# A change to a kernel

A Trainium2 kernel in Tile for eight cores. Each change is traced through the code before it is run; then its result is given, and at the end why.

## The inputs

From the reference program:

~~~python
D_MODEL = 1024
BATCH = 1
SEQ = 1024
DEPTH = 1
D_MIX = D_MODEL
D_POOL = D_MIX // 2
D_CONV = D_MIX - D_POOL
POOL_WINDOWS = (2, 4, 8, 16)
N_POOL_GROUPS = len(POOL_WINDOWS)
POOL_GROUP = D_POOL // N_POOL_GROUPS
CONV_WIDTH = 31
N_CONV_HEADS = 4
CONV_HEAD = D_CONV // N_CONV_HEADS
D_IN = D_POOL + 2 * D_CONV
N_GROUPS = 4
EXPERTS_PER_GROUP = 8
N_EXPERTS = N_GROUPS * EXPERTS_PER_GROUP
TOP_K_FINE = 2
D_EXPERT = D_MODEL // 2
MOE_BLOCK = 128
D_PLE = 256
LN_EPS = 1e-5
DN_ALPHA = (2 * DEPTH) ** 0.25
DN_BETA = (8 * DEPTH) ** -0.25
kernel_name = "hybrid_pool_conv_hmoe_deepnorm"
_drawn_inputs = setup_float32
def setup_float32(seed: int = 0) -> dict:
    key = jax.random.key(0)
    k = jax.random.split(key, 26)
    f32 = jnp.float32
    nrm = lambda kk, shape, s: jax.random.normal(kk, shape, f32) * s
    L = DEPTH
    return {
        "x": nrm(k[0], (BATCH, SEQ, D_MODEL), 1.0),
        "p": nrm(k[1], (DEPTH, BATCH, SEQ, D_PLE), 1.0),
        "w_in": nrm(k[2], (L, D_MODEL, D_IN), D_MODEL ** -0.5),
        "w_pool_mix": nrm(k[3], (L, N_POOL_GROUPS, POOL_GROUP, POOL_GROUP), POOL_GROUP ** -0.5),
        "pool_scale": 1.0 + nrm(k[4], (L, D_POOL), 0.1),
        "w_dw": nrm(k[5], (L, CONV_WIDTH, D_CONV), CONV_WIDTH ** -0.5),
        "b_dw": nrm(k[6], (L, D_CONV), 0.01),
        "conv_ln_g": 1.0 + nrm(k[7], (L, D_CONV), 0.05),
        "conv_ln_b": nrm(k[8], (L, D_CONV), 0.01),
        "w_out": nrm(k[9], (L, D_MIX, D_MODEL), D_MIX ** -0.5 * DN_BETA),
        "ln1_g": 1.0 + nrm(k[10], (L, D_MODEL), 0.05),
        "ln1_b": nrm(k[11], (L, D_MODEL), 0.01),
        "w_coarse": nrm(k[12], (L, D_MODEL, N_GROUPS), D_MODEL ** -0.5),
        "b_coarse": nrm(k[13], (L, N_GROUPS), 0.01),
        "w_fine": nrm(k[14], (L, D_MODEL, N_EXPERTS), D_MODEL ** -0.5),
        "b_fine": nrm(k[15], (L, N_EXPERTS), 0.01),
        "w_gate": nrm(k[16], (L, N_EXPERTS, D_MODEL, D_EXPERT), D_MODEL ** -0.5),
        "w_up": nrm(k[17], (L, N_EXPERTS, D_MODEL, D_EXPERT), D_MODEL ** -0.5),
        "w_down": nrm(k[18], (L, N_EXPERTS, D_EXPERT, D_MODEL), D_EXPERT ** -0.5 * DN_BETA),
        "ln2_g": 1.0 + nrm(k[19], (L, D_MODEL), 0.05),
        "ln2_b": nrm(k[20], (L, D_MODEL), 0.01),
        "w_ple_proj": nrm(k[21], (L, D_PLE, D_MODEL), D_PLE ** -0.5 * DN_BETA),
        "w_ple_gate": nrm(k[22], (L, D_MODEL, D_MODEL), D_MODEL ** -0.5),
        "ln3_g": 1.0 + nrm(k[23], (L, D_MODEL), 0.05),
        "ln3_b": nrm(k[24], (L, D_MODEL), 0.01),
    }
def setup_float32(seed=0):
    import zlib
    import numpy as np
    out = dict(_drawn_inputs(seed))
    spreads = {}
    factors = {'b_dw': 8.0,
     'conv_ln_g': 3.51,
     'conv_ln_b': 23.682,
     'ln1_b': 4.179,
     'b_coarse': 25.034,
     'b_fine': 25.139,
     'ln2_b': 6.087,
     'ln3_b': 5.698}
    for name, (base, spread) in spreads.items():
        noise = np.random.default_rng([zlib.crc32(name.encode()), seed]).standard_normal(out[name].shape)
        drawn = base * np.exp(spread * noise) if base else spread * noise
        out[name] = __import__('jax').numpy.asarray(drawn.astype(out[name].dtype))
    for name, factor in factors.items():
        out[name] = (out[name] * factor).astype(out[name].dtype)
    return out
def setup_inputs():
    return {k: jnp.asarray(v).astype(jnp.bfloat16) for k, v in setup_float32(0).items()}
~~~

## The kernel

This version passes the check below. Parts that the changes do not touch are left out, as marked.

~~~python
import concourse.bass as bass
import concourse.tile as tile
from concourse import mybir
from concourse.libnrt import CoreAddress, logical_to_physical_core_id
from concourse.replica_groups import get_dma_mask_from_physical
BF = mybir.dt.bfloat16
F32 = mybir.dt.float32
I32 = mybir.dt.int32
U32 = mybir.dt.uint32
ACT = mybir.ActivationFunctionType
ALU = mybir.AluOpType
AX = mybir.AxisListType
ALPHA = 2.0 ** 0.25
EPS = 1e-5
NC = 8
T = 128
HALO = 30
XW = T + HALO
BLK = 16
GROUPS = [list(range(8))]
ARMS = 512
def input_shard_spec():
    return {"p": (None, None, ("core_a", "core_b", "hbm"), None)}
def kernel(tc, ins, outs):
# ... lines 25 to 30 left out
    with sb_cm as sb, ps_cm as ps:
        def T_(shape, dt, name, tag=None, bufs=1):
            return sb.tile(shape, dt, name=name, tag=tag or name, bufs=bufs)
        def PA(shape, dt, name):
            return ps.tile(shape, dt, name=name, tag="A", bufs=4)
        def PC(name):
            return ps.tile([128, 512], F32, name=name, tag="C", bufs=4)
        sync_dep = mybir.DependencyInfo(mybir.DependencyClass.Sync, mybir.DependencyReason.DATA)
        chain = []
        def bulk(out, in_, depth=2, after=None):
            i = nc.sync.dma_start(out=out, in_=in_)
            if len(chain) >= depth:
                tc.add_manual_dep(i.ins, chain[-depth].ins.name, sync_dep, reason="bulk load depth")
            if after is not None:
                tc.add_manual_dep(i.ins, after.ins.name, sync_dep, reason="bulk load gate")
            chain.append(i)
            return i
        E = mybir.EngineType
        FIXED = {E.PE, E.DVE, E.Activation, E.Pool, E.SP}
        ms = tc.manual_schedule(engines=FIXED)
        ms.__enter__()
        w_in = ins["w_in"][0]
        win = [T_([128, 8, 512], BF, f"win{j}", tag=f"w3{j}") for j in range(3)]
        def load_win(j, h, eng=None):
            src = w_in[h * 512:(h + 1) * 512, j * 512:(j + 1) * 512].rearrange("(k p) c -> p k c", p=128)
            dst = win[j][:, 4 * h:4 * h + 4]
            if eng is not None:
                eng.dma_start(out=dst, in_=src)
            else:
                nc.sync.dma_start(out=dst, in_=src)
        wdw = T_([31, 512], BF, "wdw", tag="dw")
        nc.scalar.dma_start(out=wdw[:], in_=ins["w_dw"][0])
        load_win(2, 0, nc.scalar)
        pidu = T_([128, 1], U32, "pidu")
        nc.scalar.dma_start(out=pidu[:], in_=nc.partition_id_tensor[0:1, 0:1].partition_broadcast(128))
        RW = 2 * 1024
        rows = T_([1, RW + 512 + 36], BF, "rows", tag="YR")
        nc.scalar.dma_start(out=rows[:, RW:RW + 512], in_=ins["b_dw"][:, :])
        pid = nc.sync.partition_id()
        x_sb = T_([T, 1024], BF, "x_sb", tag="a2")
        xh_sb = T_([HALO, 1024], BF, "xh_sb", tag="b2")
        x2 = ins["x"][0]
        nc.sync.dma_start(out=x_sb[:], in_=x2[bass.ds(pid * T, T), :])
        hoff = (pid + 7) % 8
        nc.sync.dma_start(out=xh_sb[:], in_=x2[bass.ds(hoff * T + (T - HALO), HALO), :])
        load_win(2, 1)
        load_win(1, 0)
        load_win(1, 1)
        vec = T_([12, 128], BF, "vec")
        r = 0
        for nm in ("conv_ln_g", "conv_ln_b", "pool_scale"):
            nc.sync.dma_start(out=vec[r:r + 4, :], in_=ins[nm][0].rearrange("(r c) -> r c", c=128))
            r += 4
        load_win(0, 0)
        load_win(0, 1)
        wpm = T_([128, 4, 128], BF, "wpm")
        nc.sync.dma_start(out=wpm[:], in_=ins["w_pool_mix"][0].rearrange("g c d -> c g d"))
        wout = T_([128, 8, 1024], BF, "wout", tag="RC")
        w_out = ins["w_out"][0].rearrange("(k p) c -> p k c", p=128)
        bulk(wout[:, 0:4], w_out[:, 0:4])
        bulk(wout[:, 4:8], w_out[:, 4:8])
        wg, wu, wd = [], [], []
        def load_expert(le, after=None, part=(0, 1, 2)):
            for j, (lst, nm, k) in enumerate(((wg, "w_gate", 8), (wu, "w_up", 8), (wd, "w_down", 4))):
                if j not in part:
                    continue
                dst = T_([128, k, 4096 // k], BF, f"e{le}{j}", tag=f"w{le}{j}")
                lst.append(dst)
                sv = ins[nm][0][bass.ds(pid + 8 * le, 1)].rearrange("o (k p) c -> p (o k) c", p=128)
                for h in range(2):
                    kk = slice(h * k // 2, (h + 1) * k // 2)
                    bulk(dst[:, kk], sv[:, kk], depth=4, after=after)
        load_expert(0)
        load_expert(1, part=(0, 1))
        vec2 = T_([16, 128], BF, "vec2")
        for i, nm in enumerate(("ln2_g", "ln2_b")):
# ... lines 107 to 121 left out
        def load_small(n):
            for o, i in small[:n]:
                nc.gpsimd.dma_start(out=o, in_=i)
            del small[:n]
        ident = T_([128, 128], BF, "ident")
        g.memset(ident[:], 1.0)
        g.affine_select(out=ident[:], in_=ident[:], pattern=[[-1, 128]], compare_op=ALU.is_equal, fill=0.0, base=0, channel_multiplier=1)
        ones = T_([1, 128], BF, "ones")
# ... lines 130 to 133 left out
        v.tensor_scalar(aI[:, 0], ident[:], ALPHA, None, ALU.mult)
        v.scalar_tensor_tensor(out=aI[:, 1], in0=ident[:], scalar=ALPHA, in1=aI[:, 0], op0=ALU.mult, op1=ALU.subtract)
        mhalf = T_([128, 1], F32, "mhalf")
        v.memset(mhalf[:], -0.5)
        dum = T_([128, 1], F32, "dum")
        s.activation(dum[:], mhalf[:], ACT.Silu)
        def warm(n):
            wz = PA([128, 4, 128], F32, "wz")
            for _ in range(n):
                t.matmul(wz[:], lhsT=ident[:], rhs=ident[:].unsqueeze(1).to_broadcast([128, 4, 128]), start=True, stop=True)
        cum = T_([128, 128], BF, "cum")
        g.memset(cum[:], 1.0)
        g.affine_select(out=cum[:], in_=cum[:], pattern=[[1, 128]], compare_op=ALU.is_gt, fill=0.0, base=0, channel_multiplier=-1)
# ... lines 147 to 150 left out
        invc = T_([128, 4, 128], F32, "invc", tag="sg", bufs=2)
        def rsqrt(dst, var):
            v.tensor_scalar(dst, var, EPS, None, ALU.add)
            g.tensor_tensor(dst, dst, mhalf[:], ALU.pow)
        warm(4)
        wdwT = T_([128, 4, 31], BF, "wdwT")
        pw = PA([128, 4, 32], BF, "pw")
        for m in range(4):
            t.transpose(pw[:, m, 0:31], wdw[:, m * 128:(m + 1) * 128], ident[0:31, 0:31])
        v.tensor_scalar(wdwT[:], pw[:, :, 0:31], 0.5, None, ALU.mult)
        warm(5)
        diag = [T_([128, 31, 128], BF, f"diag{m}", tag=f"RB{m}") for m in range(4)]
        def diag_pool(m, k0, k1):
            g.affine_select(out=diag[m][:, k0:k1], in_=wdwT[:, m, k0:k1].unsqueeze(2).to_broadcast([128, k1 - k0, 128]),
                            pattern=[[0, k1 - k0], [-1, 128]], compare_op=ALU.is_equal, fill=0.0, base=0, channel_multiplier=1)
        def diag_dve(m, k0, k1):
            v.tensor_tensor(diag[m][:, k0:k1], ident[:].unsqueeze(1).to_broadcast([128, k1 - k0, 128]),
                            wdwT[:, m, k0:k1].unsqueeze(2).to_broadcast([128, k1 - k0, 128]), ALU.mult)
# ... lines 169 to 190 left out
        iot = T_([128, 32], F32, "iot")
# ... lines 192 to 202 left out
        def zmm(j):
            pz = [PA([128, XW], F32, f"pz{m}") for m in range(4)]
            for h in range(2):
                for m in range(4):
                    for k in range(4 * h, 4 * h + 4):
                        t.matmul(pz[m][:], lhsT=win[j][:, k, m * 128:(m + 1) * 128], rhs=xT[:, k, :], start=(k == 0), stop=(k == 7))
            return pz
        pm = [PC("pm0"), PC("pm1")]
# ... lines 211 to 224 left out
        rs = T_([128, 4], F32, "rs")
        xh = T_([128, 4, 128], BF, "xh", tag="aT", bufs=2)
        catT = T_([128, 8, 128], BF, "catT", tag="i2")
        vcol = T_([128, 12], F32, "vcol")
        vcol2 = T_([128, 16], F32, "vcol2")
        sa = T_([128, 4, XW], F32, "sa", tag="f2")
        sall = T_([128, 6, XW], F32, "sall", tag="B2")
        s4, s8, s16 = sall[:, 0:3], sall[:, 3:5], sall[:, 5:6]
        pl = T_([128, 4, 128], F32, "pl", tag="sg", bufs=2)
        plb = T_([128, 4, 128], BF, "plb", tag="aT", bufs=2)
        def conv(m):
            pcs[m] = PC("pc")
            for k in range(31):
                t.matmul(pcs[m][:, 0:128], lhsT=uT[:, m, k:k + 128], rhs=diag[m][:, k], start=(k == 0), stop=False)
            t.matmul(pcs[m][:, 0:128], lhsT=ones[:], rhs=rows[:, RW + m * 128:RW + (m + 1) * 128], start=False, stop=True)
        def head_stats(m):
            v.bn_stats(st6[:, m], pcs[m][:, 0:128])
            v.bn_aggr(mv[:, m], st6[:, m])
            rsqrt(rs[:, m:m + 1], mv[:, m, 1:2])
        def head_apply(m):
            v.tensor_scalar(xh[:, m], pcs[m][:, 0:128], mv[:, m, 0:1], rs[:, m:m + 1], ALU.subtract, ALU.mult)
        def head_out(m):
            pt = PA([128, 128], BF, "pt")
            t.transpose(pt[:], xh[:, m], ident[:])
            s.activation(catT[:, 4 + m], pt[:], ACT.Silu, scale=vcol[:, m:m + 1], bias=vcol[:, 4 + m:5 + m])
        def mixmm(k, ns=(0, 1)):
            for n in ns:
                t.matmul(pm[n][:], lhsT=catT[:, k, :], rhs=wout[:, k, n * 512:(n + 1) * 512], start=False, stop=(k == 7))
        conv(0)
        pv = PA([128, 12], BF, "pv")
        t.transpose(pv[:], vec[:], ident[0:12, 0:12])
        v.tensor_copy(vcol[:], pv[:])
        pz = zmm(0)
        for m in range(4):
            s.copy(up[:, m], pz[m][:])
        head_stats(0)
        head_apply(0)
# ... lines 262 to 269 left out
        for i, src in enumerate((sa[:, 0], s4[:, 0], s8[:, 0], s16[:, 0])):
# ... lines 271 to 276 left out
        conv(3)
        pp = PA([128, 4, 128], F32, "pp")
        for i in range(4):
            t.matmul(pp[:, i], lhsT=wpm[:, i], rhs=plb[:, i], start=True, stop=True)
        head_out(2)
        v.tensor_tensor(catT[:, 0:4], pp[:], vcol[:, 8:12].unsqueeze(2).to_broadcast([128, 4, 128]), ALU.mult)
        gpk = T_([128, 8], F32, "gpk")
        g.tensor_copy(gpk[:], gbpk[:, 0])
        wrg = T_([128, 8, 36], F32, "wrg", tag="f2")
        g.tensor_tensor(wrg[:], wr[:], gpk[:].unsqueeze(2).to_broadcast([128, 8, 36]), ALU.mult)
        bbc = T_([128, 8, 128], BF, "bbc", tag="d2")
        g.tensor_copy(bbc[:], gbpk[:, 1].unsqueeze(2).to_broadcast([128, 8, 128]))
        wrh = T_([128, 2, 8, 36], BF, "wrh", tag="dw")
        mixmm(4)
        mixmm(5)
        head_stats(3)
        head_apply(3)
        for k in range(4):
            mixmm(k, (0,))
        mixmm(6, (0,))
        mixmm(0, (1,))
        head_out(3)
        v.tensor_copy(wrh[:, 0], wrg[:])
        v.tensor_tensor(wrh[:, 1], wrg[:], wrh[:, 0], ALU.subtract)
        mixmm(1, (1,))
        mixmm(2, (1,))
        mixmm(7, (0,))
        mixmm(3, (1,))
        mixmm(6, (1,))
        mixmm(7, (1,))
        CW = 256 + 8
        xs0 = T_([128, 2, 8, CW], BF, "xs0", tag="RB0")
        xs1 = T_([128, 8, 512], BF, "xs1", tag="RB1")
        xr0 = T_([128, 2, 8, CW], BF, "xr0", tag="RB2")
        xr1 = T_([128, 8, 512], BF, "xr1", tag="RB3")
        g.memset(xs0[:, :, :, 256:], 0.0)
        cc_cm = tc.collective(replica_groups=GROUPS, shared_outs=[xr0[:], xr1[:]], sems=3, stream="d")
        cc = cc_cm.__enter__()
        pbr = PA([128, 36], F32, "pbr")
        for k in range(8):
            t.matmul(pbr[:], lhsT=bbc[:, k], rhs=wr[:, k], start=(k == 0), stop=False)
        t.matmul(pbr[:], lhsT=ones[:], rhs=rows[:, RW + 512:RW + 548], start=False, stop=True)
        gb01 = T_([128, 2, 1024], BF, "gb01", tag="V")
        gb = [gb01[:, 0], gb01[:, 1]] + [T_([128, 1024], BF, f"gb{i}")[:] for i in range(2, 6)]
        def gbcast(i, n):
            pb = PA([128, 512], F32, "pb")
            t.matmul(pb[:], lhsT=ones[:], rhs=rows[:, i * 1024 + n * 512:i * 1024 + (n + 1) * 512], start=True, stop=True)
            s.copy(gb[i][:, n * 512:(n + 1) * 512], pb[:])
        for n in range(2):
            for i in range(2):
                gbcast(i, n)
        warm(4)
        def ln_stats(src, tagp):
            st = T_([128, 2, 6], F32, tagp + "st")
            mv1 = T_([128, 2], F32, tagp + "mv")
            for n in range(2):
                v.bn_stats(st[:, n], src[n][:])
            return finish_stats(st, mv1, tagp)
        def finish_stats(st, mv1, tagp):
            v.bn_aggr(mv1[:], st[:])
            r1 = T_([128, 2], F32, tagp + "rs")
            rsqrt(r1[:, 0:1], mv1[:, 1:2])
            v.tensor_scalar(r1[:, 1:2], mv1[:, 0:1], r1[:, 0:1], -1.0, ALU.mult, ALU.mult)
            return mv1, r1
        def ln_apply(dst, src, mv1, r1):
            v.tensor_scalar(dst[:, 0:512], src[0][:], mv1[:, 0:1], r1[:, 0:1], ALU.subtract, ALU.mult)
            s.activation(dst[:, 512:1024], src[1][:], ACT.Identity, scale=r1[:, 0:1], bias=r1[:, 1:2])
        mv1, r1 = ln_stats(pm, "l1")
        xb = T_([128, 1024], BF, "xb", tag="i2")
        ln_apply(xb, pm, mv1, r1)
        hb = []
        for n in range(2):
            sl = slice(n * 512, (n + 1) * 512)
            ht = T_([128, 512], F32, "ht", tag="sg", bufs=2)
            hb.append(T_([128, 512], BF, f"hb{n}", tag=("ut", "dw")[n]))
            g.tensor_mul(ht[:], xb[:, sl], gb01[:, 0, sl])
            g.tensor_add(hb[n][:], ht[:], gb01[:, 1, sl])
        rbias = T_([128, 36], F32, "rbias")
        v.tensor_copy(rbias[:], pbr[:])
        ph = [PA([128, 4, 128], BF, "ph") for _ in range(2)]
        for k in range(8):
            t.transpose(ph[k // 4][:, k % 4], xb[:, k::8], ident[:])
        warm(1)
        hT = T_([128, 8, 128], BF, "hT", tag="d2")
        v.tensor_copy(hT[:, 0:4], ph[0][:])
        s.copy(hT[:, 4:8], ph[1][:])
        pr = PA([128, 36], F32, "pr")
        for k in range(8):
            for q in range(2):
                t.matmul(pr[:], lhsT=hT[:, k], rhs=wrh[:, q, k], start=(q == 0 and k == 0), stop=(q == 1 and k == 7))
        warm(3)
        L = T_([128, 36], F32, "L")
        v.tensor_add(L[:], pr[:], rbias[:])
        cm = T_([128, 2], F32, "cm")
        v.tensor_reduce(cm[:, 0:1], L[:, 0:4], AX.X, ALU.max)
        ng = T_([128, 4], F32, "ng")
        v.tensor_scalar(ng[:], L[:, 0:4], cm[:, 0:1], -1e30, ALU.is_lt, ALU.mult)
# ... lines 374 to 379 left out
        v.tensor_scalar(mask[:], fmf, m8[:, 1:2], None, ALU.is_ge)
        pp_ = PA([128, 32], F32, "ppos")
        t.matmul(pp_[:], lhsT=cum[:], rhs=mask[:], start=True, stop=True)
        pcnt = PA([128, 32], F32, "pcnt")
        t.matmul(pcnt[:], lhsT=allones[:], rhs=mask[:], start=True, stop=True)
        warm(1)
        oh = T_([128, 2, 2, 8, 2, BLK], BF, "oh", tag="e2")
        posv = pp_[:].rearrange("p (h l S) -> p h S l", S=8, h=2)
        def onehot(eng, src, b, h):
            eng.tensor_tensor(oh[:, b, h], src[:, h].unsqueeze(3).to_broadcast([128, 8, 2, BLK]),
                            iot[:, b * BLK:(b + 1) * BLK].unsqueeze(1).unsqueeze(1).to_broadcast([128, 8, 2, BLK]), ALU.is_equal)
        ys = T_([128, 8, 1024], BF, "ys", tag="RC")
        yr = T_([128, 8, 1024], BF, "yr", tag="YR")
        onehot(v, posv, 0, 0)
        onehot(v, posv, 0, 1)
        s.copy(xs0[:, 0, :, 256:260], pcnt[:].rearrange("p (l S) -> p S l", S=8))
        pos = T_([128, 32], F32, "pos")
        s.copy(pos[:], pp_[:])
        poss = pos[:].rearrange("p (h l S) -> p h S l", S=8, h=2)
        def send(i, xs_, xr_):
            return cc.remote_dma_broadcast_einops(xr_, xs_, remote_sem=cc.sems[i], rearrange="R P S F -> S P R F")
        for h in range(2):
            for k2 in range(4):
                pd = PA([128, 2, 8, 32], F32, "pd")
                for j in range(2):
                    k = 2 * k2 + j
                    t.matmul(pd[:, j], lhsT=hb[k // 4][:, (k % 4) * 128:(k % 4 + 1) * 128], rhs=oh[:, 0, h].rearrange("p S l a -> p (S l a)"), start=True, stop=True)
                (v.tensor_copy if k2 % 2 else s.copy)(xs0[:, h, :, k2 * 64:(k2 + 1) * 64].rearrange("p S (k c) -> p k S c", k=2), pd[:])
            inc = send(h, xs0[:, h], xr0[:, h])
            if h == 0:
                load_expert(1, cc.last_trigger, part=(2,))
        for h in range(2):
            cc.wait_inc(cc.sems[h], inc, acquire=[xr0[:, h]])
        load_expert(2, cc.last_trigger)
        def gateup(b, le):
            def rhs(k):
                if b == 0:
                    c = k * 32 + (le % 2) * BLK
                    return xr0[:, le // 2, :, c:c + BLK]
                c = k * 64 + le * BLK
                return xr1[:, :, c:c + BLK]
            return ffn_in(wg[le], wu[le], rhs)
        def ffn_in(wg_, wu_, rhs):
            pg = PA([128, 4, 128], F32, "pg")
            pu = PA([128, 4, 128], F32, "pu")
            for dst, w in ((pg, wg_), (pu, wu_)):
                for m in range(4):
                    for k in range(8):
                        t.matmul(dst[:, m], lhsT=w[:, k, m * 128:(m + 1) * 128], rhs=rhs(k), start=(k == 0), stop=(k == 7))
            sg = sb.tile([128, 512], F32, name="sg", tag="sg", bufs=2)
            s.activation(sg[:], pg[:].rearrange("p m c -> p (m c)"), ACT.Silu)
            aT = sb.tile([128, 4, 128], BF, name="aT", tag="aT", bufs=2)
            v.tensor_mul(aT[:].rearrange("p m c -> p (m c)"), sg[:], pu[:].rearrange("p m c -> p (m c)"))
            return aT
        def down(b, le, aT):
            u = b * 4 + le
            for n in range(2):
                py = PC("py")
                for k in range(4):
                    t.matmul(py[:], lhsT=aT[:, k], rhs=wd[le][:, k, n * 512:(n + 1) * 512], start=(k == 0), stop=(k == 3))
                if n == 0:
                    v.tensor_copy(ys[:, u, 0:512], py[:])
                else:
                    s.copy(ys[:, u, 512:1024], py[:])
        def ysend(u, sem=None, sl=slice(0, 1024)):
            return cc.remote_dma_broadcast_einops(yr[u * BLK:(u + 1) * BLK, :, sl], ys[:, u, sl], remote_sem=cc.sems[u if sem is None else sem],
                                                  rearrange="R (S a) d -> S a R d", sizes={"S": 8, "a": BLK})
        def second(le):
            with tc.If((flags // (2 ** le)) % 2 > 0):
                down(1, le, gateup(1, le))
        onehot(v, poss, 1, 0)
        onehot(v, poss, 1, 1)
        SLOTS = 2 * BLK
        key = T_([1, 32], F32, "key", tag="tg")
        v.scalar_tensor_tensor(out=key[:], in0=pcnt[0:1, :], scalar=32.0, in1=iot[0:1, :], op0=ALU.mult, op1=ALU.add)
        v.tensor_scalar(key[:], key[:], 256.0, None, ALU.add)
        key8 = T_([1, 8], F32, "key8")
        v.max(key8[:], key[:])
        keyi = T_([1, 8], I32, "keyi")
        v.tensor_copy(keyi[:], key8[:])
        v.tensor_scalar(key8[:], key8[:], float((SLOTS + 1) * 32), None, ALU.is_ge)
        v.tensor_reduce(key[:, 0:1], key8[:], AX.X, ALU.add)
        warm(7)
        aT = gateup(0, 0)
        for k in range(8):
            pd = PA([128, 2, 8, 32], F32, "pd")
            t.matmul(pd[:], lhsT=hb[k // 4][:, (k % 4) * 128:(k % 4 + 1) * 128], rhs=oh[:, 1].rearrange("p h S l a -> p (h S l a)"), start=True, stop=True)
            (v.tensor_copy if k % 2 else s.copy)(xs1[:, :, k * 64:(k + 1) * 64].rearrange("p S (h c) -> p h S c", h=2), pd[:])
        inc = send(2, xs1[:], xr1[:])
        cc.wait_inc(cc.sems[2], inc, acquire=[xr1[:]])
        cc_cm.__exit__(None, None, None)
        load_expert(3)
        cmx = T_([1, 4], F32, "cmx")
        v.tensor_reduce(cmx[:], xr0[0:1, 0, :, 256:260].rearrange("p R l -> p l R"), AX.X, ALU.max)
        v.tensor_scalar(cmx[:, 0:4], cmx[:, 0:4], float(BLK), None, ALU.is_gt)
        for l in range(1, 4):
            v.scalar_tensor_tensor(out=cmx[:, 0:1], in0=cmx[:, l:l + 1], scalar=float(2 ** l), in1=cmx[:, 0:1], op0=ALU.mult, op1=ALU.add)
        cmi = T_([1, 1], I32, "cmi")
        v.scalar_tensor_tensor(out=cmx[:, 0:1], in0=key[:, 0:1], scalar=16.0, in1=cmx[:, 0:1], op0=ALU.mult, op1=ALU.add)
# ... lines 479 to 488 left out
        wm = T_([128, 32], F32, "wm")
        v.scalar_tensor_tensor(out=wm[:], in0=dd[:, 0, 4:36], scalar=1.0, in1=mask[:], op0=ALU.mult, op1=ALU.mult, accum_out=sc[:, 1:2])
        v.tensor_mul(sc[:, 2:3], sc[:, 0:1], sc[:, 1:2])
        v.reciprocal(sc[:, 3:4], sc[:, 2:3])
        v.tensor_scalar(wm[:], wm[:], sc[:, 3:4], None, ALU.mult)
        ovw = T_([128, 32], F32, "ovw")
        v.scalar_tensor_tensor(out=ovw[:], in0=pos[:], scalar=float(SLOTS - 256), in1=wm[:], op0=ALU.is_ge, op1=ALU.mult)
        ohw = T_([128, 8, 2, 2, 2, BLK], BF, "ohw", tag="a2")
        wmv = wm[:].rearrange("p (h l S) -> p h S l", S=8, h=2)
        for b in range(2):
            for h in range(2):
                g.tensor_tensor(ohw[:, :, b, h], oh[:, b, h], wmv[:, h].unsqueeze(3).to_broadcast([128, 8, 2, BLK]), ALU.mult)
        r1a = T_([128, 2], F32, "r1a")
        v.tensor_scalar(r1a[:], r1[:], ALPHA, None, ALU.mult)
        v1 = [T_([128, 512], F32, "v10", tag="c2"), T_([128, 512], F32, "v11", tag="f2")]
        for n in range(2):
# ... lines 505 to 507 left out
        g.memset(ys[:, 4:8], 0.0)
        for n in range(2):
            g.tensor_mul(v1[n][:], v1[n][:], gb01[:, 0, n * 512:(n + 1) * 512])
        a1 = gateup(0, 1)
        for n in range(2):
            sl = slice(n * 512, (n + 1) * 512)
            v.scalar_tensor_tensor(out=v1[n][:], in0=gb01[:, 1, sl], scalar=ALPHA, in1=v1[n][:], op0=ALU.mult, op1=ALU.add)
            s.copy(bhl[:, 0, sl], v1[n][:])
            g.tensor_sub(bhl[:, 1, sl], v1[n][:], bhl[:, 0, sl])
        ALL = (E.PE, E.DVE, E.Activation, E.Pool, E.SP)
        flags = nc.values_load(cmi[0:1, 0:1], engines=ALL, min_val=0, max_val=143)
        down(0, 0, aT)
        cc_cm = tc.collective(replica_groups=GROUPS, shared_outs=[yr[:]], sems=9, stream="y")
        cc = cc_cm.__enter__()
        ysend(0)
        pwt = PA([128, 8, 128], BF, "pwt")
        for R in range(8):
            t.transpose(pwt[:, R], ohw[:, R].rearrange("p b h l a -> p (b h l a)"), ident[:])
        v.tensor_copy(WcT[:], pwt[:])
        a2 = gateup(0, 2)
        down(0, 1, a1)
        ysend(1)
        second(0)
# ... lines 531 to 546 left out
        inc = ysend(7)
# ... lines 548 to 551 left out
        for n in range(2):
            for q in range(2):
                t.matmul(pco[n][:], lhsT=ident[:], rhs=bhl[:, q, n * 512:(n + 1) * 512], start=(q == 0), stop=False)
        down(0, 3, a3)
        ysend(3, 3, slice(0, 512))
        ysend(3, 8, slice(512, 1024))
        pT = T_([128, 2, 128], BF, "pT", tag="i2")
        ppt = PA([128, 2, 128], BF, "ppt")
        for k in range(2):
            t.transpose(ppt[:, k], pt_sb[:, k * 128:(k + 1) * 128], ident[:])
        v.tensor_scalar(pT[:], ppt[:], 0.5, None, ALU.mult)
        hTf = T_([128, 8, 128], BF, "hTf", tag="d2")
        fw = [T_([128, k, 4096 // k], BF, f"fw{j}", tag=f"w2{j}") for j, k in enumerate((8, 8, 4))]
# ... lines 565 to 567 left out
        with tc.If(nov > 0) as tail:
            for q in range(2):
                pf = PA([128, 4, 128], BF, "pf")
                for k in range(4):
                    t.transpose(pf[:, k], hb[q][:, k * 128:(k + 1) * 128], ident[:])
                v.tensor_copy(hTf[:, 4 * q:4 * q + 4], pf[:])
            with tc.For_i(0, nov) as it:
                kv = nc.values_load(keyi[0:1, bass.ds(it, 1)], engines=(E.DVE, E.Pool), min_val=0, max_val=128 * 32 + 31)
                e = kv % 32
                for j, nm in enumerate(("w_gate", "w_up", "w_down")):
                    nc.gpsimd.dma_start(out=fw[j][:], in_=ins[nm][0][bass.ds(e, 1)].rearrange("o (k p) c -> p (o k) c", p=128))
                v.tensor_scalar(dgo[:], ident[:], ovw[:, bass.ds(e, 1)], None, ALU.mult)
# ... lines 580 to 590 left out
        for i, nm in enumerate(("ln2_g", "ln2_b", "ln3_g", "ln3_b")):
            bulk(gb[i + 2], ins[nm][0].partition_broadcast(128), depth=4, after=cc.last_trigger)
        for u in (0, 1, 2, 4, 5, 6, 7):
            cc.wait_inc(cc.sems[u], inc, acquire=[yr[:]])
        cc.wait_inc(cc.sems[3], inc, acquire=[yr[:, :, 0:512]])
        cc.wait_inc(cc.sems[8], inc, acquire=[yr[:, :, 512:1024]])
        cc_cm.__exit__(None, None, None)
        oab = [T_([128, 8, 512], BF, f"oa{n}", tag=f"RB{2 + n}") for n in range(2)]
        oa = [oab[0][:, :, 0:256], oab[0][:, :, 256:512], oab[1][:]]
        cc_cm = tc.collective(replica_groups=GROUPS, shared_outs=[oab[0][:], oab[1][:]], sems=3, stream="o")
        cc = cc_cm.__enter__()
# ... lines 602 to 615 left out
        ND = 5
# ... lines 617 to 663 left out
        CUT = (0, 256, 512, 1024)
        SL = [slice(CUT[n], CUT[n + 1]) for n in range(3)]
        for sl in SL:
            v.scalar_tensor_tensor(out=ob[:, sl], in0=x3[:, sl], scalar=r3[:, 0:1], in1=gb[5][:, sl], op0=ALU.mult, op1=ALU.add)
        for arm in tc.SwitchCoreId(engines=(E.Pool,), n=ARMS):
# ... lines 669 to 674 left out
            if rank == 0:
                cc.wait_entry_barrier(synchronizes=[])
                inc = sum(get_dma_mask_from_physical(logical_to_physical_core_id(first + r, node), to).bit_count() for r in range(1, NC))
                for n in range(3):
                    cc.wait_inc(cc.sems[n], inc, acquire=[oa[n]])
                continue
            for n in range(3):
# ... lines 682 to 692 left out
~~~

## The check

Each version is built for the chip and then run in the instruction-level simulator with its race detector on. The run must end, and the outputs must be finite and agree with the reference within bounds. A version can fail by a data race, a semaphore race, a deadlock, NaN or inf, wrong values, a read of memory that it has not written, or a refusal by the build. The simulator fills memory that was never written with NaN and refuses most reads of bytes that still belong to an earlier tile. Tile gives a tile its slot at its first write; tiles of one tag take their slots in the order in which the code first writes them, while other ready work may be reordered; a deadlock over slots is found when the kernel is built.

## Change 1, to the kernel above

~~~diff
--- before.py
+++ after.py
@@ -60,7 +60,8 @@
                 nc.sync.dma_start(out=dst, in_=src)
         wdw = T_([31, 512], BF, "wdw", tag="dw")
         nc.scalar.dma_start(out=wdw[:], in_=ins["w_dw"][0])
-        load_win(2, 0, nc.scalar)
+        wq = w_in[0:512, 1024:1536].rearrange("(k p) c -> p k c", p=128)
+        nc.scalar.dma_start(out=win[2][:, 0:2], in_=wq[:, 0:2])
         pidu = T_([128, 1], U32, "pidu")
         nc.scalar.dma_start(out=pidu[:], in_=nc.partition_id_tensor[0:1, 0:1].partition_broadcast(128))
         RW = 2 * 1024
@@ -73,14 +74,18 @@
         nc.sync.dma_start(out=x_sb[:], in_=x2[bass.ds(pid * T, T), :])
         hoff = (pid + 7) % 8
         nc.sync.dma_start(out=xh_sb[:], in_=x2[bass.ds(hoff * T + (T - HALO), HALO), :])
+        nc.sync.dma_start(out=win[2][:, 2:4], in_=wq[:, 2:4])
         load_win(2, 1)
         load_win(1, 0)
         load_win(1, 1)
-        vec = T_([12, 128], BF, "vec")
+        vec = T_([28, 128], BF, "vec")
         r = 0
         for nm in ("conv_ln_g", "conv_ln_b", "pool_scale"):
             nc.sync.dma_start(out=vec[r:r + 4, :], in_=ins[nm][0].rearrange("(r c) -> r c", c=128))
             r += 4
+        for nm in ("ln1_g", "ln1_b"):
+            nc.sync.dma_start(out=vec[r:r + 8, :], in_=ins[nm][0].rearrange("(r c) -> r c", c=128))
+            r += 8
         load_win(0, 0)
         load_win(0, 1)
         wpm = T_([128, 4, 128], BF, "wpm")
@@ -225,7 +230,7 @@
         rs = T_([128, 4], F32, "rs")
         xh = T_([128, 4, 128], BF, "xh", tag="aT", bufs=2)
         catT = T_([128, 8, 128], BF, "catT", tag="i2")
-        vcol = T_([128, 12], F32, "vcol")
+        vcol = T_([128, 28], F32, "vcol")
         vcol2 = T_([128, 16], F32, "vcol2")
         sa = T_([128, 4, XW], F32, "sa", tag="f2")
         sall = T_([128, 6, XW], F32, "sall", tag="B2")
@@ -251,8 +256,8 @@
             for n in ns:
                 t.matmul(pm[n][:], lhsT=catT[:, k, :], rhs=wout[:, k, n * 512:(n + 1) * 512], start=False, stop=(k == 7))
         conv(0)
-        pv = PA([128, 12], BF, "pv")
-        t.transpose(pv[:], vec[:], ident[0:12, 0:12])
+        pv = PA([128, 28], BF, "pv")
+        t.transpose(pv[:], vec[:], ident[0:28, 0:28])
         v.tensor_copy(vcol[:], pv[:])
         pz = zmm(0)
         for m in range(4):
@@ -278,6 +283,8 @@
         pp = PA([128, 4, 128], F32, "pp")
         for i in range(4):
             t.matmul(pp[:, i], lhsT=wpm[:, i], rhs=plb[:, i], start=True, stop=True)
+        mixmm(4)
+        mixmm(5)
         head_out(2)
         v.tensor_tensor(catT[:, 0:4], pp[:], vcol[:, 8:12].unsqueeze(2).to_broadcast([128, 4, 128]), ALU.mult)
         gpk = T_([128, 8], F32, "gpk")
@@ -287,8 +294,6 @@
         bbc = T_([128, 8, 128], BF, "bbc", tag="d2")
         g.tensor_copy(bbc[:], gbpk[:, 1].unsqueeze(2).to_broadcast([128, 8, 128]))
         wrh = T_([128, 2, 8, 36], BF, "wrh", tag="dw")
-        mixmm(4)
-        mixmm(5)
         head_stats(3)
         head_apply(3)
         for k in range(4):
@@ -304,12 +309,15 @@
         mixmm(3, (1,))
         mixmm(6, (1,))
         mixmm(7, (1,))
-        CW = 256 + 8
-        xs0 = T_([128, 2, 8, CW], BF, "xs0", tag="RB0")
+        C0 = 8 * BLK
+        C1 = 8 * 3 * BLK + 8
+        xs0 = T_([128, 8 * (C0 + C1)], BF, "xs0", tag="RB0")
         xs1 = T_([128, 8, 512], BF, "xs1", tag="RB1")
-        xr0 = T_([128, 2, 8, CW], BF, "xr0", tag="RB2")
+        xr0 = T_([128, 8 * (C0 + C1)], BF, "xr0", tag="RB2")
         xr1 = T_([128, 8, 512], BF, "xr1", tag="RB3")
-        g.memset(xs0[:, :, :, 256:], 0.0)
+        xsa, xra = [q[:, 0:8 * C0].rearrange("p (S c) -> p S c", S=8) for q in (xs0, xr0)]
+        xsb, xrb = [q[:, 8 * C0:].rearrange("p (S c) -> p S c", S=8) for q in (xs0, xr0)]
+        g.memset(xsb[:, :, C1 - 8:], 0.0)
         cc_cm = tc.collective(replica_groups=GROUPS, shared_outs=[xr0[:], xr1[:]], sems=3, stream="d")
         cc = cc_cm.__enter__()
         pbr = PA([128, 36], F32, "pbr")
@@ -322,10 +330,7 @@
             pb = PA([128, 512], F32, "pb")
             t.matmul(pb[:], lhsT=ones[:], rhs=rows[:, i * 1024 + n * 512:i * 1024 + (n + 1) * 512], start=True, stop=True)
             s.copy(gb[i][:, n * 512:(n + 1) * 512], pb[:])
-        for n in range(2):
-            for i in range(2):
-                gbcast(i, n)
-        warm(4)
+        warm(6)
         def ln_stats(src, tagp):
             st = T_([128, 2, 6], F32, tagp + "st")
             mv1 = T_([128, 2], F32, tagp + "mv")
@@ -341,32 +346,39 @@
         def ln_apply(dst, src, mv1, r1):
             v.tensor_scalar(dst[:, 0:512], src[0][:], mv1[:, 0:1], r1[:, 0:1], ALU.subtract, ALU.mult)
             s.activation(dst[:, 512:1024], src[1][:], ACT.Identity, scale=r1[:, 0:1], bias=r1[:, 1:2])
-        mv1, r1 = ln_stats(pm, "l1")
+        st1 = T_([128, 2, 6], F32, "l1st")
+        mv1 = T_([128, 2], F32, "l1mv")
+        for n in range(2):
+            v.bn_stats(st1[:, n], pm[n][:])
+        v.bn_aggr(mv1[:], st1[:])
+        nm1 = T_([128, 1], F32, "nm1")
+        v.tensor_scalar(nm1[:], mv1[:, 0:1], -1.0, None, ALU.mult)
+        xc = [T_([128, 512], BF, "xc0", tag="ut"), T_([128, 512], BF, "xc1", tag="aT", bufs=2)]
+        v.tensor_scalar(xc[0][:], pm[0][:], mv1[:, 0:1], None, ALU.subtract)
+        s.activation(xc[1][:], pm[1][:], ACT.Identity, bias=nm1[:, 0:1])
+        r1 = T_([128, 2], F32, "l1rs")
+        rsqrt(r1[:, 0:1], mv1[:, 1:2])
+        v.tensor_scalar(r1[:, 1:2], mv1[:, 0:1], r1[:, 0:1], -1.0, ALU.mult, ALU.mult)
         xb = T_([128, 1024], BF, "xb", tag="i2")
-        ln_apply(xb, pm, mv1, r1)
-        hb = []
-        for n in range(2):
-            sl = slice(n * 512, (n + 1) * 512)
-            ht = T_([128, 512], F32, "ht", tag="sg", bufs=2)
-            hb.append(T_([128, 512], BF, f"hb{n}", tag=("ut", "dw")[n]))
-            g.tensor_mul(ht[:], xb[:, sl], gb01[:, 0, sl])
-            g.tensor_add(hb[n][:], ht[:], gb01[:, 1, sl])
         rbias = T_([128, 36], F32, "rbias")
         v.tensor_copy(rbias[:], pbr[:])
         ph = [PA([128, 4, 128], BF, "ph") for _ in range(2)]
         for k in range(8):
-            t.transpose(ph[k // 4][:, k % 4], xb[:, k::8], ident[:])
+            for j in range(2):
+                t.transpose(ph[k // 4][64 * j:64 * j + 64, k % 4], xc[j][:, k::8], ident[:])
         warm(1)
         hT = T_([128, 8, 128], BF, "hT", tag="d2")
         v.tensor_copy(hT[:, 0:4], ph[0][:])
         s.copy(hT[:, 4:8], ph[1][:])
+        for n in range(2):
+            s.activation(xb[:, n * 512:(n + 1) * 512], pm[n][:], ACT.Identity, scale=r1[:, 0:1], bias=r1[:, 1:2])
         pr = PA([128, 36], F32, "pr")
         for k in range(8):
             for q in range(2):
                 t.matmul(pr[:], lhsT=hT[:, k], rhs=wrh[:, q, k], start=(q == 0 and k == 0), stop=(q == 1 and k == 7))
         warm(3)
         L = T_([128, 36], F32, "L")
-        v.tensor_add(L[:], pr[:], rbias[:])
+        v.scalar_tensor_tensor(out=L[:], in0=pr[:], scalar=r1[:, 0:1], in1=rbias[:], op0=ALU.mult, op1=ALU.add)
         cm = T_([128, 2], F32, "cm")
         v.tensor_reduce(cm[:, 0:1], L[:, 0:4], AX.X, ALU.max)
         ng = T_([128, 4], F32, "ng")
@@ -383,39 +395,51 @@
         pcnt = PA([128, 32], F32, "pcnt")
         t.matmul(pcnt[:], lhsT=allones[:], rhs=mask[:], start=True, stop=True)
         warm(1)
-        oh = T_([128, 2, 2, 8, 2, BLK], BF, "oh", tag="e2")
-        posv = pp_[:].rearrange("p (h l S) -> p h S l", S=8, h=2)
-        def onehot(eng, src, b, h):
-            eng.tensor_tensor(oh[:, b, h], src[:, h].unsqueeze(3).to_broadcast([128, 8, 2, BLK]),
-                            iot[:, b * BLK:(b + 1) * BLK].unsqueeze(1).unsqueeze(1).to_broadcast([128, 8, 2, BLK]), ALU.is_equal)
+        oh = T_([128, 2, 8, 4, BLK], BF, "oh", tag="e2")
+        def onehot(src, b, l0, l1):
+            v.tensor_tensor(oh[:, b, :, l0:l1], src[:, :, l0:l1].unsqueeze(3).to_broadcast([128, 8, l1 - l0, BLK]),
+                            iot[:, b * BLK:(b + 1) * BLK].unsqueeze(1).unsqueeze(1).to_broadcast([128, 8, l1 - l0, BLK]), ALU.is_equal)
         ys = T_([128, 8, 1024], BF, "ys", tag="RC")
         yr = T_([128, 8, 1024], BF, "yr", tag="YR")
-        onehot(v, posv, 0, 0)
-        onehot(v, posv, 0, 1)
-        s.copy(xs0[:, 0, :, 256:260], pcnt[:].rearrange("p (l S) -> p S l", S=8))
+        posv = pp_[:].rearrange("p (l S) -> p S l", S=8)
+        onehot(posv, 0, 0, 1)
+        onehot(posv, 0, 1, 4)
         pos = T_([128, 32], F32, "pos")
-        s.copy(pos[:], pp_[:])
-        poss = pos[:].rearrange("p (h l S) -> p h S l", S=8, h=2)
+        poss = pos[:].rearrange("p (l S) -> p S l", S=8)
         def send(i, xs_, xr_):
             return cc.remote_dma_broadcast_einops(xr_, xs_, remote_sem=cc.sems[i], rearrange="R P S F -> S P R F")
-        for h in range(2):
-            for k2 in range(4):
-                pd = PA([128, 2, 8, 32], F32, "pd")
-                for j in range(2):
-                    k = 2 * k2 + j
-                    t.matmul(pd[:, j], lhsT=hb[k // 4][:, (k % 4) * 128:(k % 4 + 1) * 128], rhs=oh[:, 0, h].rearrange("p S l a -> p (S l a)"), start=True, stop=True)
-                (v.tensor_copy if k2 % 2 else s.copy)(xs0[:, h, :, k2 * 64:(k2 + 1) * 64].rearrange("p S (k c) -> p k S c", k=2), pd[:])
-            inc = send(h, xs0[:, h], xr0[:, h])
-            if h == 0:
-                load_expert(1, cc.last_trigger, part=(2,))
-        for h in range(2):
-            cc.wait_inc(cc.sems[h], inc, acquire=[xr0[:, h]])
+        def h_out(on_v, out, in_, k):
+            if on_v:
+                v.tensor_scalar(out, in_, vcol[:, 12 + k:13 + k], vcol[:, 20 + k:21 + k], ALU.mult, ALU.add)
+            else:
+                s.activation(out, in_, ACT.Identity, scale=vcol[:, 12 + k:13 + k], bias=vcol[:, 20 + k:21 + k])
+        pda = [PA([128, 4, 8, BLK], F32, "pda") for _ in range(2)]
+        for k in (0, 4, 1, 5, 2, 6, 3, 7):
+            t.matmul(pda[k // 4][:, k % 4], lhsT=xb[:, k * 128:(k + 1) * 128], rhs=oh[:, 0, :, 0], start=True, stop=True)
+        for k in (0, 4, 1, 5, 2, 6, 3, 7):
+            h_out(k < 4, xsa[:, :, k * BLK:(k + 1) * BLK], pda[k // 4][:, k % 4], k)
+        inc = send(0, xsa, xra)
+        load_expert(1, cc.last_trigger, part=(2,))
+        s.copy(pos[:], pp_[:])
+        s.copy(xsb[:, :, C1 - 8:C1 - 4], pcnt[:].rearrange("p (l S) -> p S l", S=8))
+        for k in range(8):
+            pd = PA([128, 8, 3 * BLK], F32, "pd")
+            t.matmul(pd[:], lhsT=xb[:, k * 128:(k + 1) * 128], rhs=oh[:, 0, :, 1:4].rearrange("p S l a -> p S (l a)"), start=True, stop=True)
+            h_out(k % 2 == 0, xsb[:, :, k * 3 * BLK:(k + 1) * 3 * BLK], pd[:], k)
+        send(1, xsb, xrb)
+        cc.wait_inc(cc.sems[0], inc, acquire=[xra])
+        cc.wait_inc(cc.sems[1], inc, acquire=[xrb])
         load_expert(2, cc.last_trigger)
+        for n in range(2):
+            for i in range(2):
+                gbcast(i, n)
         def gateup(b, le):
             def rhs(k):
+                if b == 0 and le == 0:
+                    return xra[:, :, k * BLK:(k + 1) * BLK]
                 if b == 0:
-                    c = k * 32 + (le % 2) * BLK
-                    return xr0[:, le // 2, :, c:c + BLK]
+                    c = k * 3 * BLK + (le - 1) * BLK
+                    return xrb[:, :, c:c + BLK]
                 c = k * 64 + le * BLK
                 return xr1[:, :, c:c + BLK]
             return ffn_in(wg[le], wu[le], rhs)
@@ -447,8 +471,7 @@
         def second(le):
             with tc.If((flags // (2 ** le)) % 2 > 0):
                 down(1, le, gateup(1, le))
-        onehot(v, poss, 1, 0)
-        onehot(v, poss, 1, 1)
+        onehot(poss, 1, 0, 4)
         SLOTS = 2 * BLK
         key = T_([1, 32], F32, "key", tag="tg")
         v.scalar_tensor_tensor(out=key[:], in0=pcnt[0:1, :], scalar=32.0, in1=iot[0:1, :], op0=ALU.mult, op1=ALU.add)
@@ -459,18 +482,17 @@
         v.tensor_copy(keyi[:], key8[:])
         v.tensor_scalar(key8[:], key8[:], float((SLOTS + 1) * 32), None, ALU.is_ge)
         v.tensor_reduce(key[:, 0:1], key8[:], AX.X, ALU.add)
-        warm(7)
         aT = gateup(0, 0)
         for k in range(8):
-            pd = PA([128, 2, 8, 32], F32, "pd")
-            t.matmul(pd[:], lhsT=hb[k // 4][:, (k % 4) * 128:(k % 4 + 1) * 128], rhs=oh[:, 1].rearrange("p h S l a -> p (h S l a)"), start=True, stop=True)
-            (v.tensor_copy if k % 2 else s.copy)(xs1[:, :, k * 64:(k + 1) * 64].rearrange("p S (h c) -> p h S c", h=2), pd[:])
+            pd = PA([128, 8, 4 * BLK], F32, "pd")
+            t.matmul(pd[:], lhsT=xb[:, k * 128:(k + 1) * 128], rhs=oh[:, 1].rearrange("p S l a -> p S (l a)"), start=True, stop=True)
+            h_out(k % 2 == 1, xs1[:, :, k * 64:(k + 1) * 64], pd[:], k)
         inc = send(2, xs1[:], xr1[:])
         cc.wait_inc(cc.sems[2], inc, acquire=[xr1[:]])
         cc_cm.__exit__(None, None, None)
         load_expert(3)
         cmx = T_([1, 4], F32, "cmx")
-        v.tensor_reduce(cmx[:], xr0[0:1, 0, :, 256:260].rearrange("p R l -> p l R"), AX.X, ALU.max)
+        v.tensor_reduce(cmx[:], xrb[0:1, :, C1 - 8:C1 - 4].rearrange("p R l -> p l R"), AX.X, ALU.max)
         v.tensor_scalar(cmx[:, 0:4], cmx[:, 0:4], float(BLK), None, ALU.is_gt)
         for l in range(1, 4):
             v.scalar_tensor_tensor(out=cmx[:, 0:1], in0=cmx[:, l:l + 1], scalar=float(2 ** l), in1=cmx[:, 0:1], op0=ALU.mult, op1=ALU.add)
@@ -493,11 +515,10 @@
         v.tensor_scalar(wm[:], wm[:], sc[:, 3:4], None, ALU.mult)
         ovw = T_([128, 32], F32, "ovw")
         v.scalar_tensor_tensor(out=ovw[:], in0=pos[:], scalar=float(SLOTS - 256), in1=wm[:], op0=ALU.is_ge, op1=ALU.mult)
-        ohw = T_([128, 8, 2, 2, 2, BLK], BF, "ohw", tag="a2")
-        wmv = wm[:].rearrange("p (h l S) -> p h S l", S=8, h=2)
+        ohw = T_([128, 8, 2, 4, BLK], BF, "ohw", tag="a2")
+        wmv = wm[:].rearrange("p (l S) -> p S l", S=8)
         for b in range(2):
-            for h in range(2):
-                g.tensor_tensor(ohw[:, :, b, h], oh[:, b, h], wmv[:, h].unsqueeze(3).to_broadcast([128, 8, 2, BLK]), ALU.mult)
+            g.tensor_tensor(ohw[:, :, b], oh[:, b], wmv.unsqueeze(3).to_broadcast([128, 8, 4, BLK]), ALU.mult)
         r1a = T_([128, 2], F32, "r1a")
         v.tensor_scalar(r1a[:], r1[:], ALPHA, None, ALU.mult)
         v1 = [T_([128, 512], F32, "v10", tag="c2"), T_([128, 512], F32, "v11", tag="f2")]
@@ -522,7 +543,7 @@
         ysend(0)
         pwt = PA([128, 8, 128], BF, "pwt")
         for R in range(8):
-            t.transpose(pwt[:, R], ohw[:, R].rearrange("p b h l a -> p (b h l a)"), ident[:])
+            t.transpose(pwt[:, R], ohw[:, R].rearrange("p b l a -> p (b l a)"), ident[:])
         v.tensor_copy(WcT[:], pwt[:])
         a2 = gateup(0, 2)
         down(0, 1, a1)
@@ -569,8 +590,9 @@
             for q in range(2):
                 pf = PA([128, 4, 128], BF, "pf")
                 for k in range(4):
-                    t.transpose(pf[:, k], hb[q][:, k * 128:(k + 1) * 128], ident[:])
-                v.tensor_copy(hTf[:, 4 * q:4 * q + 4], pf[:])
+                    t.transpose(pf[:, k], xb[:, (4 * q + k) * 128:(4 * q + k + 1) * 128], ident[:])
+                for k in range(4):
+                    h_out(True, hTf[:, 4 * q + k], pf[:, k], 4 * q + k)
             with tc.For_i(0, nov) as it:
                 kv = nc.values_load(keyi[0:1, bass.ds(it, 1)], engines=(E.DVE, E.Pool), min_val=0, max_val=128 * 32 + 31)
                 e = kv % 32
~~~

### Trace

1. The hunks in order.
 - The `win[2]` first half is loaded as `[:, 0:2]` on the scalar queue and `[:, 2:4]` on the sync queue.
 - `vec` grows to 28 rows with ln1_g and ln1_b; `vcol` and `pv` become 28 wide.
 - `mixmm(4)` and `mixmm(5)` move ahead of `head_out(2)`.
 - `xs0` and `xr0` (tags RB0, RB2) become flat and are split into xsa/xsb and xra/xrb.
 - `gbcast` moves behind the waits, and `warm(4)` becomes `warm(6)`.
 - LN1 is split into centred `xc` tiles (tags ut, aT), half-height transposes and a later `xb` (tag i2). `hb` (tags ut, dw) and `ht` are gone.
 - `L` is scaled by `r1`.
 - `oh` becomes [128,2,8,4,16], with new sends, `pda`, `pd`, `h_out` and `gateup` indices.
 - `warm(7)` is removed and `ohw` is reshaped.
 - The overflow tail transposes `xb` in place of `hb`.

2. `win[2]` load. `wq = w_in[0:512, 1024:1536]` is what `load_win(2, 0)` read: h=0 gives rows 0:512 and j=2 gives columns 1024:1536. Slices 0:2 and 2:4 cover k 0..3, and `load_win(2, 1)` covers 4..7. All eight k are written, each once.

3. `vec`. Three names of 4 rows fill 0..11, then ln1_g fills 12..19 and ln1_b 20..27. Row 12+k holds channels 128k..128k+127, so after the transpose `vcol[:, 12 + k]` is the gain of chunk k with the channel on the partition. `h_out` uses exactly 12+k and 20+k. The dispatch output partition is the channel within chunk k (`lhsT=xb[:, k*128:...]`), which agrees. `vcol` grows by 64 bytes per partition.

4. `mixmm(4)`, `mixmm(5)`. They read `catT[:, 4]` and `catT[:, 5]`, written by `head_out(0)` and `head_out(1)`. Those calls lie in omitted lines, but the unchanged code also has only `head_out(2)` and `head_out(3)` printed after that gap. The accumulation into `pm` has start=False either way, and k=7, which has the stop, still comes last for each n, so the move of 4 and 5 does not matter.

5. `xs0` layout. C0 = 128 and C1 = 392, so there are 8*(128+392) = 4160 elements or 8320 B, against 2*8*264*2 = 8448 B before; the slot shrinks. xsa takes elements 0..1023 and xsb 1024..4159 as 8 rows of 392. Per row, the `h_out` writes at k=0 fill 0..47 and at k=7 fill 336..383; counts fill 384..387, and the memset covers 384..391. Every byte sent is written.

6. Centred LN. `xc[0]` is pm0 minus the mean on VectorE; `xc[1]` adds `nm1` = -mean on ScalarE. `xc[j][:, k::8]` gives 64 columns, channels 512j + k + 8i, which land on partition 64j + i. The former `xb[:, k::8]` placed channel k + 8q on partition q, and q = 64j + i matches. Output partitions 0 and 64 are column-tile starts that the Trainium skill's tensor-engine page allows (0/32/64/96). The scale is restored by `L = pr * r1 + rbias`: one PSUM tensor (`pr`), one SBUF tensor (`rbias`) and a pointer scalar. That is legal, and algebraically the same as normalising first.

7. Tag aT has two slots: xh, plb, then xc1, then the `aT` tiles. xc1 needs xh released, whose last read is `head_out(3)`, earlier on PE. xc1's own last read is the transposes before `pr`. Tag ut: xc0 follows `uT`, last read by `conv(3)`. No cycle there on the printed lines.

8. PSUM tag A, four slots. At dispatch `ppos` and `pcnt` are live, and `pda` takes two more: 4*8*16*4 = 2048 B, one bank each. `pd` then needs a free slot: `pda[0]` frees after its four VectorE reads, `pda[1]` after its four ScalarE reads, and `ppos` after `s.copy(pos...)`. `pcnt` stays to the `key` line, leaving three slots to rotate. Does ScalarE order block it? The pos copy precedes the `pd` evacuations in code, so no.

9. Indices. For `gateup` at le=3, c = k*48 + 32, inside 48. The oh free order is (b, S, l, a). The transposed `ohw[:, R]` gives (b l a), and the old (b h l a) with h*2+l equals the same flat index. `posv` is "(l S)" with l = 0..3, equal to the old (h l).

10. `gbcast` late. `rows` (tag YR) is now read after the first collective's waits. `yr` shares YR, but it is first touched by the "y" collective, after the gbcast lines. `gb01` is first read at the v1 products, after gbcast. That order holds.

11. The tail. The new lines are `t.transpose(pf[:, k], xb[:, (4 * q + k) * 128:...], ident[:])` inside `with tc.If(nov > 0) as tail:`. Which slot holds `xb`? Its line is `xb = T_([128, 1024], BF, "xb", tag="i2")`, and `T_` has bufs=1, so tag i2 has one slot. Who else uses i2? `catT` came earlier and is finished after the mix matmuls. Between `down(0, 3, a3)` and the tail stands `pT = T_([128, 2, 128], BF, "pT", tag="i2")`, first written by `v.tensor_scalar(pT[:], ppt[:], 0.5, None, ALU.mult)`. The diff leaves both lines alone.

12. Follow it. The write to `pT` needs the only i2 slot, so it waits for `xb`'s release. That release depends on every accessor of `xb`, and the last one is now the tail's transposes for q=1, k=3. Those lie in the If block, later in code than the `pT` write. DVE is in `FIXED` under `manual_schedule`, so the `pT` write stays ahead of the tail's DVE work. The If body contains `h_out(True, hTf...)` on DVE, reading `pf`, and is scheduled as a unit. The `pT` write therefore waits for the block, and the block's DVE part stands behind the `pT` write. Could a second buffer or another tag break it? None is given.

13. Why the unchanged version does not meet this: there the tail read `hb`, in ut and dw, and no printed tile takes those tags after it. `xb`'s printed reads ended well before `pT`. A read at runtime is not needed for the cycle: the accessor is recorded whether or not `nov` is 0.

14. Weighing. Layouts, scales, waits and PSUM slots close on the printed lines. The i2 slot is a certain cycle on any schedule, met when slots are given out at build. No operand refusal was found ahead of it. The forecast is a slot deadlock between `pT` and `xb`.

Verdict before the run: it deadlocks (chance of passing: 4 in 100).

### Result

The version deadlocked.

~~~text
concourse.bass_interp.DeadlockException: Deadlock detected!
Tile pT_1678 (needed by I-1682, InstTensorScalarPtr from kernel.py::583) is waiting for a slot of tag 'i2' of pool 'sb' (bufs=1); all of that tag's slots are held by xb_660.
If the tiles on a line above must be live at the same time, raise bufs= for their tag or give some of them another tag.
Core 0, ins I-1693, InstRegisterAlu from kernel.py::589 deadlocked waiting for instruction I-1682, InstTensorScalarPtr from kernel.py::583 to start in instruction I-1693
Core 0, ins I-1689, BassTileConditionalBlock from kernel.py::589 deadlocked waiting for instruction I-1693, InstRegisterAlu from kernel.py::589 to start in instruction I-1689
Core 0, ins I-1865, InstDMACopy from kernel.py::41 deadlocked waiting for instruction I-1689, BassTileConditionalBlock from kernel.py::589 to start in instruction I-1865
Core 0, ins I-1866, InstDMACopy from kernel.py::41 deadlocked waiting for instruction I-1865, InstDMACopy from kernel.py::41 to start in instruction I-1866
Core 0, ins I-1867, InstDMACopy from kernel.py::41 deadlocked waiting for instruction I-1866, InstDMACopy from kernel.py::41 to start in instruction I-1867
Core 0, ins I-1869, InstRemoteWaitInc from kernel.py::616 deadlocked waiting for instruction I-1689, BassTileConditionalBlock from kernel.py::589 to start in instruction I-1869
Core 0, ins I-1870, InstRemoteWaitInc from kernel.py::616 deadlocked waiting for instruction I-1869, InstRemoteWaitInc from kernel.py::616 to complete in instruction I-1870
Core 0, ins I-1871, InstRemoteWaitInc from kernel.py::616 deadlocked waiting for instruction I-1870, InstRemoteWaitInc from kernel.py::616 to complete in instruction I-1871
Core 0, ins I-1872, InstRemoteWaitInc from kernels/tile_own_db4a6d4
~~~

## Trying a fix

Steps 11 and 12 found this fault: `pT_1678` is the tile first written at line 583, `xb_660` holds the only `i2` slot through its tail transposes, and I-1693 and I-1689 are the tail at line 589, queued behind I-1682. The printed message is cut at its end.

~~~diff
--- before.py
+++ after.py
@@ -577,5 +577,5 @@
         ysend(3, 3, slice(0, 512))
         ysend(3, 8, slice(512, 1024))
-        pT = T_([128, 2, 128], BF, "pT", tag="i2")
+        pT = T_([128, 2, 128], BF, "pT", tag="dw")
         ppt = PA([128, 2, 128], BF, "ppt")
         for k in range(2):
~~~

The change freed tag `dw` of `hb1`, which used to hold it through the tail. Now its last printed tile is `wrh`, read last by the `pr` matmuls, long before `pT`. `pT` needs 512 bytes against 1152 for `wrh`, so no space is added, and `xb` keeps `i2`. The risk is a left-out later tile in `dw` written before the last read of `pT`, or a fault that the deadlock hid. Both seem less likely than a pass. Chance of passing: 77 in 100.

The patched version passed the check.

The run confirms that the one-line patch removes the cycle and that no left-out line of this kernel conflicts with `pT` in `dw`; it was not run on a chip. The patch cures the fault: no order is added and no part of the change is given up. Tag `ut` would likely serve too: its last printed tile, `xc0`, is last read by the transposes into `ph`.

## Why change 1 failed

The rule is that a tile keeps its tag's slot until its last accessor in the code, taken or not at run time; the message names the holder and leaves that rule unspoken. That the tail's block stays behind the `pT` write by the fixed order under `manual_schedule` is likely: the message gives the wait, not its reason. Before the change the same `pT` line was safe because the tail read `hb`, in tags ut and dw.

On a chip. The build stops while the instructions are being ordered, so no program exists and nothing reaches a chip.

The trace in hindsight. Steps 11 and 12 decided it, and they hold.

Step 10 is false as an order of execution where "`rows` (tag YR) is now read after the first collective's waits": `cc.wait_inc` executes nothing here and orders later uses of its `acquire=` buffers, and `rows` is not one. The read comes after the waits in the text only. Step 7 says too much where "xc1 needs xh released": tag aT has two slots, and the one held by `plb`, last read by the matmuls into `pp`, would serve as well. The cycle that step 14 calls certain "on any schedule" needs the tail's block to stay behind the `pT` write, which step 12 drew from the fixed order of DVE.

Step 4 leaned on left-out lines for `head_out(0)` and `head_out(1)`, and step 7 for the tag of `uT`. The patched version leaves `mixmm(4)` and `mixmm(5)` ahead of `head_out(2)`, `xc0` in ut, the xsa/xsb layout and the half-height transposes as the change made them, so its pass settles those doubts for the check.

To carry over. When a change gives an existing tile a later reader, list every tile of that tag first written between the old last read and the new one. With bufs=1, one such tile ahead of the new reader closes a cycle if that reader, or the block it stands in, must follow the tile's write.
